# A change to a kernel

A Trainium2 kernel in raw Bass. Each change is traced through the code before it is run; then its result is given, and at the end why.

## The inputs

From the reference program:

~~~python
D_MODEL = 1024
BATCH = 1
SEQ = 512
DEPTH = 2
DEC_BATCH = 8
DEC_SEQ = 1
PAST_LEN = 256
PAGE_SIZE = 128
N_EVEN = (DEPTH + 1) // 2
N_ODD = DEPTH // 2
D_MIX = D_MODEL
H_A = 4
DV_A = D_MIX // 2 // H_A
DK_A = DV_A // 2
GLA_RANK = 16
GLA_TAU = 16.0
H_B = 4
DK_B = D_MIX // 2 // H_B
DV_B = DK_B
CONV_W = 4
H_C = 8
HD_C = D_MIX // 2 // H_C
D_RNN = D_MIX // 2
H_D = 8
BD_D = D_RNN // H_D
RG_C = 8.0
D_FF = ((8 * D_MODEL // 3 + 255) // 256) * 256
CHUNK = 64
Q_BLOCK = 128
EPS = 1e-6
EVEN_SIZES = (H_A * DK_A, H_A * DK_A, H_A * DV_A, H_A * DV_A, GLA_RANK, 3 * H_B * DK_B, H_B * DV_B, H_B, H_B)
ODD_SIZES = (H_C * HD_C, H_C * HD_C, H_C * HD_C, D_RNN, D_RNN)
D_IN_EVEN = sum(EVEN_SIZES)
D_IN_ODD = sum(ODD_SIZES)
kernel_name = 'hybrid_gla_gdn_stickbreak_rglru_macaron_step'
~~~

The reference program's inputs, by name, type and shape:

~~~text
x_prompt: float32 [1, 512, 1024]
x_sample: float32 [8, 1, 1024]
state_gla: float32 [1, 8, 4, 64, 128]
state_gdn: float32 [1, 8, 4, 128, 128]
state_gdn_conv: float32 [1, 8, 3, 1536]
cache_sb_k: float32 [1, 20, 128, 8, 64]
cache_sb_v: float32 [1, 20, 128, 8, 64]
state_rg_h: float32 [1, 8, 512]
state_rg_conv: float32 [1, 8, 3, 512]
page_table: int32 [8, 2]
ln_ffn: float32 [2, 2, 1024]
ffn_w_gate: float32 [2, 2, 1024, 2816]
ffn_w_up: float32 [2, 2, 1024, 2816]
ffn_w_down: float32 [2, 2, 2816, 1024]
ln_mix_e: float32 [1, 1024]
w_in_e: float32 [1, 1024, 3608]
gla_w_gate: float32 [1, 16, 256]
gla_b_gate: float32 [1, 256]
gla_onorm: float32 [1, 128]
gdn_conv_w: float32 [1, 4, 1536]
gdn_a_log: float32 [1, 4]
gdn_dt_bias: float32 [1, 4]
gdn_onorm: float32 [1, 128]
w_out_e: float32 [1, 1024, 1024]
ln_mix_o: float32 [1, 1024]
w_in_o: float32 [1, 1024, 2560]
sb_bias: float32 [1, 8]
rg_conv_w: float32 [1, 4, 512]
rg_conv_b: float32 [1, 512]
rg_w_a: float32 [1, 8, 64, 64]
rg_b_a: float32 [1, 512]
rg_w_x: float32 [1, 8, 64, 64]
rg_b_x: float32 [1, 512]
rg_lambda: float32 [1, 512]
w_out_o: float32 [1, 1024, 1024]
ln_final: float32 [1024]
~~~

## The kernel

This version passes the check below. Parts that the changes do not touch are left out, as marked.

~~~python
from contextlib import ExitStack
import concourse.bass as bass
from concourse import mybir
F32 = mybir.dt.float32
F32R = mybir.dt.float32r
I32 = mybir.dt.int32
ACT = mybir.ActivationFunctionType
ALU = mybir.AluOpType
AX = mybir.AxisListType
P = 128
EPS = 1e-6
GLA_TAU = 16.0
# ... lines 13 to 20 left out
def loop(engine, first, last, body):
    if last - first == 1:
        body(first)
    elif last > first:
        with engine.Fori(first, last) as t:
            body(t)
def build_step(nc, i, o):
# ... lines 28 to 33 left out
    KD, KF = DM // P, FF // P
    NB = TP // P
    LAYERS = i["ln_ffn"].shape[0]
    HB = i["gdn_a_log"].shape[1]
# ... lines 38 to 87 left out
    with ctx:
# ... lines 89 to 92 left out
        ident = sb("ident", [P, P])
# ... lines 94 to 105 left out
        PS = ctx.enter_context(nc.psum_tensor("PS", [P, 8, 512], F32))
        def pair(n):
            return PS[:, 2 * n:2 * n + 2, 0:HALF]
        def two(ap):
            return ap.rearrange("p (a b) -> p a b", a=2)
        def banks(n, m):
            return PS[:, n:n + m, :].rearrange("p a b -> p (a b)")
# ... lines 113 to 157 left out
        masks = sb("masks", [P, 7, P], F32, st)
        keep = sb("keep", [P, P], F32, st)
# ... lines 160 to 193 left out
        after = sb("after", [P, P], F32, st)
        before = sb("before", [P, P], F32, st)
# ... lines 196 to 225 left out
        dif = sb("dif", [P, HB, P], F32, st)
        EG = sb("EG", [P, HB, P], F32, st)
        QKr = sb("QKr", [P, HB, P], F32, st)
        Lt = sb("Lt", [P, HB, P], F32, st)
        DT = sb("DT", [P, HB, P], F32, st)
        Dm = sb("Dm", [P, HB, P], F32, st)
# ... lines 232 to 255 left out
        x_ready, sq_ready, ssum_zero, ssum_added = sem("x_ready"), sem("sq_ready"), sem("ssum_zero"), sem("ssum_added")
        norm_sum, ln_ready, rstd_ready = sem("norm_sum"), sem("ln_ready"), sem("rstd_ready")
        h_hi, h_lo = sem("h_hi"), sem("h_lo")
# ... lines 259 to 272 left out
        (gb_bc, gb_eg, gb_dif, gb_rel, gb_kq, gb_qkr, gb_dt0, gb_lm, gb_dm, gb_kv, gb_ks, gb_vb, gb_d0, gb_d0c, gb_t1, gb_t1c,
         gb_dd, gb_ddc, gb_wt, gb_vn, gb_vnc, gb_o, gb_oc, gb_s, gb_sc, gb_qg, gb_c1, gb_c2) = (
            sem("gb_" + n) for n in ("bc eg dif rel kq qkr dt0 lm dm kv ks vb d0 d0c t1 t1c dd ddc wt vn vnc o oc "
# ... lines 276 to 278 left out
        o_hi, o_lo = sem("o_hi"), sem("o_lo")
# ... lines 280 to 309 left out
                def body(t):
                    for q in range(4):
                        if not (f == 0 and isinstance(t, int) and t == 0 and q < STAGE_SLOTS):
                            unit_free(b + 4 * t + q)
                        load(b + q, (wu if q % 2 else wg)[:, :, bass.ds((2 * t + q // 2) * P, P)])
# ... lines 315 to 320 left out
                def body(t):
                    for q in range(4 * PARTS):
                        unit_free(b + 4 * PARTS * t + q)
                        k = q % PARTS * UNIT
                        n = min(UNIT, KF - k)
                        load(b + q, wd[:, k:k + n, bass.ds((4 * t + q // PARTS) * P, P)], n)
                loop(sp, 0, KD // 4, body)
            def tiles4(b, w, column, first, last):
                def body(t):
                    for q in range(4):
                        unit_free(b + 4 * t + q)
                        load(b + q, w[:, :, bass.ds((4 * (t - first) + q) * P + column, P)])
# ... lines 333 to 362 left out
        def _(pool):
# ... lines 364 to 369 left out
            pool.memset(ident[:], 1.0).then_inc(consts, 1)
# ... lines 371 to 373 left out
            def mix_e():
# ... lines 375 to 385 left out
                pool.memset(masks[:], 0.0).then_inc(e_consts, 1)
                pool.memset(keep[:], 1.0).then_inc(e_consts, 1)
# ... lines 388 to 426 left out
                for c in range(NB):
                    pool.wait_ge(gb_dt0, c + 1)
                    for l in range(LEVELS):
                        m = masks[:, l + 1:l + 2, :].to_broadcast([P, HB, P])
                        pool.tensor_tensor(cut(l), Lt[:], m, ALU.mult).then_inc(gb_lm, 1)
# ... lines 432 to 438 left out
            def mix_o():
# ... lines 440 to 443 left out
                pool.dma_start(sbb[:, 0, :], i["sb_bias"][0:1, :].to_broadcast([P, HC])).then_inc(o_loaded, 16)
# ... lines 445 to 521 left out
        def _(act):
# ... lines 523 to 532 left out
            def square(k, m, slot):
                act.wait_ge(x_ready, KD * k + m + 1)
                if not isinstance(m, int) or m >= 2 or k:
                    act.wait_ge(ssum_added, KD * k + m - 1)
                act.activation(tmp[:, slot, :], tile(xT, m), ACT.Square).then_inc(sq_ready, 1)
                if k < LAST_NORM:
                    act.activation(tile(hh, m), tile(xT, m), ACT.Copy, scale=prm[:, bass.ds(m + NORM_PRM[k], 1)])\
                       .then_inc(h_hi, 1)
            def norm(k):
                act.preload_act_table(ACT.Ln)
                act.wait_ge(norm_sum, k + 1)
                act.activation(two(rstd[:]), pair(3), ACT.Ln, scale=1.0 / DM, bias=EPS)\
# ... lines 545 to 549 left out
            def ffn_in(s, f):
# ... lines 551 to 556 left out
                def body(t):
                    for a in range(2):
                        n = KF * f + 2 * t + a
                        split_ahead(b, 4, t, 2 * a)
                        act.wait_ge(gate_read, n + 1)
                        act.activation(tmp[:, a, :], tmp[:, a, :], ACT.Silu).then_inc(gate_ready, 1)
                        split_ahead(b, 4, t, 2 * a + 1)
                        act.wait_ge(prod_ready, n + 1)
                        act.activation(act_h[:, bass.ds(2 * t + a, 1), :].rearrange("p a b -> p (a b)"),
                                       tmp[:, 2 + a, :], ACT.Copy).then_inc(act_hi, 1)
                body(0)
                loop(act, 1, KF // 2, body)
            def ffn_down(s, f):
                b = FIRST[f"down{f}"]
                def body(t):
                    for a in range(4):
                        for c in range(PARTS):
                            split_ahead(b, 4 * PARTS, t, PARTS * a + c)
                        square(s + 1, 4 * t + a, a % 2)
# ... lines 576 to 578 left out
                else:
                    loop(act, 0, KD // 4, body)
            chain = [0]
            def link(ins):
                chain[0] += 1
                ins.then_inc(act_chain, 1)
                act.wait_ge(act_chain, chain[0])
            def out_proj(s, name):
                b = FIRST[name]
                def body(t):
                    for a in range(4):
                        split_ahead(b, 4, t, a)
                        square(s + 1, 4 * t + a, a % 2)
                loop(act, 0, KD // 4, body)
            def project_e():
# ... lines 594 to 599 left out
                def body(t):
                    for q in range(4):
                        n = 4 * t + q
                        first = isinstance(t, int) and t == 0
                        split_ahead(b + 1, 4, t, q)
                        if not first or q:
                            silu(n - 1, (q + 1) % 2)
                body(0)
                loop(act, 1, QKV // 4, body)
# ... lines 609 to 620 left out
            def softplus_abs(dst, src, bias):
                link(act.activation(dst, src, ACT.Abs, bias=bias))
                link(act.activation(dst, dst, ACT.Exp, scale=-1.0))
# ... lines 624 to 633 left out
            def gla_gates():
                act.wait_ge(gla_z, 1)
                for h in range(HP):
                    softplus_abs(two(tmp[:, h, :]), pair(h), col("gla_b_gate", h)).then_inc(gla_sp, 1)
# ... lines 638 to 641 left out
            def unit_rn(n, scale):
# ... lines 643 to 645 left out
                link(act.activation(two(tmp[:, 2 + n % 2, :]), pair(n % 2), ACT.Ln, scale=scale, bias=EPS))
# ... lines 647 to 653 left out
            def gla_even(c):
                if c:
                    act.wait_ge(ga_vt, c)
                    act.activation(vtA[:].rearrange("p a b -> p (a b)"), banks(2, 1), ACT.Copy).then_inc(ga_vtc, 1)
                    act.wait_ge(ga_att, c)
                    act.activation(attT[:].rearrange("p a b t -> p a (b t)"), PS[:, 0:2, 0:HP * P], ACT.Copy)\
                       .then_inc(ga_attc, 1)
                    act.wait_ge(ga_kdt, c)
                    act.activation(kdtA[:].rearrange("p a b -> p (a b)"), banks(3, 1)[:, 0:HP * P], ACT.Copy)\
# ... lines 663 to 668 left out
            def gla_odd(c):
                if c:
                    act.wait_ge(ga_o, c)
                    act.activation(prE[:, AV:AV + HA, (c - 1) * P:c * P].rearrange("p (h q) t -> p q h t", q=2),
                                   PS[:, 4:6, 0:HP * P].rearrange("p q (h t) -> p q h t", h=HP), ACT.Copy)\
# ... lines 674 to 677 left out
                    act.activation(eA[:], gG[:, :, c * P:(c + 1) * P], ACT.Exp, scale=1.0 / GLA_TAU).then_inc(ga_exp, 1)
            def silu_gates():
                act.wait_ge(pe_read, E_TILES + 1)
                for n in range(AR, E_TILES, 4):
                    act.activation(prE[:, n:n + 4, :], prE[:, n:n + 4, :], ACT.Silu)
            def gdn_decays(c):
                act.wait_ge(gb_dif, c + 1)
                act.activation(dif[:], dif[:], ACT.Exp).then_inc(gb_rel, 1)
                act.activation(colS[:, 0, :], colGB[:, c, 32:32 + HB], ACT.Exp)
# ... lines 687 to 692 stand in the diff
                act.wait_ge(gb_kv, c + 1)
                act.wait_ge(gb_c1, c + 1)
                for h in range(HB):
# ... lines 696 to 703 stand in the diff
                        act.activation(T1[:, HB // 2 * a:HB // 2 * (a + 1), :].rearrange("p h t -> p (h t)"),
                                       banks(4 * a, 1)[:, 0:HB // 2 * P], ACT.Copy).then_inc(gb_t1c, 1)
                    update_products(LEVELS * c + l)
                    if c == 0 and l == 0:
                        silu_gates()
                act.wait_ge(gb_vn, c + 1)
                act.activation(T1[:].rearrange("p a b -> p (a b)"), banks(7, 1), ACT.Copy, scale=-1.0)\
                   .then_inc(gb_vnc, 1)
# ... lines 712 to 714 left out
                act.activation(prE[:, BV:BV + HB, t], banks(4, 1).rearrange("p (h t) -> p h t", h=HB), ACT.Copy)\
                   .then_inc(gb_oc, 1)
            def samples_e():
# ... lines 718 to 722 left out
                act.activation(kqR[:], banks(0, 1)[0:2 * HB * TS, 0:DV], ACT.Copy).then_inc(sa_ksc, 1)
                act.wait_ge(sa_ks, 2)
                act.activation(qaR[:], banks(1, 1)[0:HA * TS, 0:DV], ACT.Copy).then_inc(sa_ksc, 1)
                act.wait_ge(sa_r, 1)
                act.activation(vaR[:].rearrange("p a b -> p (a b)"), banks(1, 1)[0:TS, :], ACT.Copy).then_inc(sa_rc, 1)
                act.wait_ge(sa_r, 2)
                act.activation(vnR[:], banks(0, 1)[0:HB * TS, 0:DV], ACT.Copy).then_inc(sa_rc, 1)
            def update_products(j):
                act.wait_ge(sa_b, j + 1)
                for e in range(2):
# ... lines 733 to 737 left out
                    act.activation(kvS[:, n % 4, :], banks(7 if j % 2 else 3, 1)[:, e * P:(e + 1) * P], ACT.Copy,
                                   scale=prE[:, k, b:b + 1]).then_inc(sa_kv, 1)
            def out_norm_e():
# ... lines 741 to 745 left out
                for n in range(HA + HB + 2):
# ... lines 747 to 750 left out
                    if n >= 2:
                        m = n - 2
                        act.wait_ge(hn_done, 2 * HB + m + 1)
                        act.activation(oE[:, AR + m, :], prE[:, AV + m if m < HA else BV + m - HA, :], ACT.Copy)\
# ... lines 755 to 770 left out
            def rg_gates(m):
                act.wait_ge(rg_z, m + 1)
                act.activation(two(rgR[:, m, :]), pair(2), ACT.Sigmoid, bias=col("rg_b_a", m)).then_inc(rg_sig, 1)
                act.activation(two(rgI[:, m, :]), pair(3), ACT.Sigmoid, bias=col("rg_b_x", m)).then_inc(rg_sig, 1)
# ... lines 775 to 781 left out
            def rg_mult_root(m):
                act.preload_act_table_set(LN_EXP)
                act.wait_ge(rg_m, m + 1)
                link(act.activation(rgR[:, m, :], rgR[:, m, :], ACT.Ln, bias=1e-37))
                act.activation(rgR[:, m, :], rgR[:, m, :], ACT.Exp, scale=0.5).then_inc(rg_mult, 1)
            def rows_o():
                act.wait_ge(rg_od, KR)
                for n in range(NB):
                    act.wait_ge(kv_t, NB + n + 1)
                    act.activation(ktok[:, n, :], banks(4 + n, 1), ACT.Copy).then_inc(k_rows, 1)
                for n, rows in enumerate((1 + TS, TAIL)):
                    act.wait_ge(row_t, 4 + n)
                    act.activation(rowX[0:rows, n, :], banks(3 + n, 1)[0:rows, :], ACT.Copy).then_inc(k_rows, 1)
            def stick():
# ... lines 796 to 798 left out
                for h in range(HC + 2):
                    if h < HC:
# ... lines 801 to 811 left out
                        link(act.activation(skL[:], skL[:], ACT.Exp, scale=-1.0))
# ... lines 813 to 817 left out
                    if h >= 2:
# ... lines 819 to 821 left out
                        act.activation(prO[r, OQ + n // 2, 0:TP], banks(6, 1)[r, :], ACT.Copy).then_inc(sk_oc, 1)
            def samples_o():
# ... lines 824 to 836 left out
                act.activation(prO[:, OQ:OQ + KC, TP:TOK], banks(5, 1)[:, 0:KC * TS].rearrange("p (m b) -> p m b", m=KC),
                               ACT.Copy).then_inc(sm_oc, 1)
# ... lines 839 to 841 left out
                for m in range(KC + KR):
                    act.activation(oO[:, OK + m if m < KC else OX + m - KC, :],
                                   prO[:, OQ + m if m < KC else OY + m - KC, :], ACT.Copy).then_inc(o_hi, 1)
# ... lines 845 to 857 left out
            for m in range(KD):
                act.wait_ge(setup_t, 3 + m)
                act.activation(xT[:, m, 0:TP], banks(m % 4, 1), ACT.Copy).then_inc(x_ready, 1)
# ... lines 861 to 881 left out
            for m in range(KD):
                act.wait_ge(y_t, m + 1)
                act.activation(yrow[:, :, m * P:(m + 1) * P], banks(m % 4, 1).rearrange("p (b n) -> p b n", b=NB), ACT.Copy)\
                   .then_inc(y_row, 1)
            for a in range(2):
                act.activation(ysrow[:, a * 512:(a + 1) * 512], banks(4 + a, 1)[0:TS, :], ACT.Copy).then_inc(y_row, 1)
        @block.vector
        def _(dve):
            def split(b, per, t, q):
# ... lines 891 to 893 left out
                if not isinstance(t, int) or s + per * t >= SPLIT_SLOTS:
                    dve.wait_ge(unit_done, s + per * t - SPLIT_SLOTS + 1)
                dve.tensor_tensor(wlo[:, slot, :], stage[:, s % STAGE_SLOTS, :], whi[:, slot, :].bitcast(F32),
                                  ALU.subtract).then_inc(lo_ready, 1)
            def split_ahead(b, per, t, q):
                if not isinstance(t, int) or b + per * t + q + LOOKAHEAD < UNITS:
# ... lines 900 to 904 left out
            def add_square(k, m, slot):
                dve.wait_ge(sq_ready, KD * k + m + 1)
                dve.wait_ge(ssum_zero, k + 1)
                if not isinstance(m, int) or m or k:
                    dve.wait_ge(ssum_added, KD * k + m)
                dve.tensor_tensor(ssum[:], ssum[:], tmp[:, slot, :], ALU.add).then_inc(ssum_added, 1)
                if k < LAST_NORM:
                    dve.wait_ge(h_hi, KD * k + m + 1)
                    dve.scalar_tensor_tensor(out=tile(hl, m), in0=tile(xT, m), scalar=prm[:, bass.ds(m + NORM_PRM[k], 1)],
                                             in1=tile(hh, m).bitcast(F32), op0=ALU.mult, op1=ALU.subtract)\
# ... lines 915 to 926 left out
            def ffn_in(s, f):
                b = FIRST[f"in{f}"]
                def body(t):
                    for a in range(2):
                        n = KF * f + 2 * t + a
                        first = isinstance(t, int) and t == 0
                        split_ahead(b, 4, t, 2 * a)
                        dve.wait_ge(unit_done, b + 4 * t + 2 * a + 1)
                        if first:
                            dve.wait_ge(rstd_ready, s + 1)
                            dve.wait_ge(ssum_added, KD * (s + 1))
                        else:
                            dve.wait_ge(prod_ready, n - 1)
                        take(two(tmp[:, a, :]), pair(2 * a)).then_inc(gate_read, 1)
                        split_ahead(b, 4, t, 2 * a + 1)
                        dve.wait_ge(unit_done, b + 4 * t + 2 * a + 2)
                        if not first or n >= 2:
                            dve.wait_ge(act_lo, n - 1)
                        take(two(tmp[:, 2 + a, :]), pair(2 * a + 1)).then_inc(up_read, 1)
                        dve.wait_ge(up_read, n + 1)
                        dve.wait_ge(gate_ready, n + 1)
                        dve.tensor_tensor(tmp[:, 2 + a, :], tmp[:, a, :], tmp[:, 2 + a, :], ALU.mult)\
                           .then_inc(prod_ready, 1)
                        dve.wait_ge(act_hi, n + 1)
                        dve.tensor_tensor(tile(act_l, 2 * t + a), tmp[:, 2 + a, :],
                                          tile(act_h, 2 * t + a).bitcast(F32), ALU.subtract).then_inc(act_lo, 1)
                    if first:
                        zero_sum(s + 1)
                body(0)
                loop(dve, 1, KF // 2, body)
            def update(s, m, done, psum, scale):
                dve.wait_ge(unit_done, done)
                x = xT[:, bass.ds(m, 1), :].rearrange("p a (b c) -> p (a b) c", b=2)
                dve.scalar_tensor_tensor(out=x, in0=psum, scalar=scale, in1=x, op0=ALU.mult, op1=ALU.add)\
                   .then_inc(x_ready, 1)
            def ffn_down(s, f):
                b = FIRST[f"down{f}"]
                def body(t):
                    for a in range(4):
                        for c in range(PARTS):
                            split_ahead(b, 4 * PARTS, t, PARTS * a + c)
                        update(s, 4 * t + a, b + 4 * PARTS * t + PARTS * (a + 1), pair(a), 0.5)
                        add_square(s + 1, 4 * t + a, a % 2)
# ... lines 970 to 972 left out
                else:
                    loop(dve, 0, KD // 4, body)
            chain = [0]
            def link(ins):
                chain[0] += 1
                ins.then_inc(dve_chain, 1)
                dve.wait_ge(dve_chain, chain[0])
            def out_proj(s, name):
                b = FIRST[name]
# ... lines 982 to 988 stand in the diff
                def w(k):
                    return prm[:, bass.ds(wcol(k, n), 1)]
                y = tmp[:, slot, :]
                dve.wait_ge(done, step)
                dve.tensor_scalar(y, raw[:, slot, CW - 1:CW - 1 + TOK], w(CW - 1), None, ALU.mult).then_inc(cstep, 1)
                for k in range(CW - 1):
                    dve.wait_ge(cstep, step_n + (1 if k == 0 else 2 * k))
                    dve.scalar_tensor_tensor(out=y[:, 0:TP], in0=raw[:, slot, k:k + TP], scalar=w(k), in1=y[:, 0:TP],
# ... lines 997 to 1004 left out
            def project_e(s):
# ... lines 1006 to 1011 left out
                dve.scalar_tensor_tensor(out=two(small[:]), in0=pair(2)[0:96], scalar=1.0, in1=two(rstd[0:96, :]),
                                         op0=ALU.mult, op1=ALU.mult).then_inc(pe_read, 1)
                def body(t):
                    for q in range(4):
                        n = 4 * t + q
                        split_ahead(b + 1, 4, t, q)
                        dve.wait_ge(unit_done, b + 2 + 4 * t + q)
                        if isinstance(t, int) and t == 0 and q < 2:
                            dve.wait_ge(ssum_added, KD * (s + 1))
                        else:
                            dve.wait_ge(conv_step, 8 * (n - 1))
                            dve.wait_ge(silu_e, n - 1)
                        take(two(rawE[:, q % 2, CW - 1:CW - 1 + TOK]), pair(q)).then_inc(pe_read, 1)
                        conv(n, q % 2, rawE, histG, lambda k, n: PRM["gdn_conv_w"] + k * QKV + n, tailE,
                             pe_read, n + 2, None, 8 * n, conv_step)
                body(0)
                zero_sum(s + 1)
                loop(dve, 1, QKV // 4, body)
                for n in range(QKV, E_TILES):
                    split_ahead(b + 1, 4, 0, n)
                    dve.wait_ge(unit_done, b + 2 + n)
                    take(two(prE[:, n, :]), pair(tile_pair(n)), DKA ** -0.5 if n < AK else 1.0).then_inc(pe_read, 1)
# ... lines 1034 to 1042 left out
            def gdn_gates():
# ... lines 1044 to 1047 left out
                link(dve.tensor_scalar(small[r, :], small[r, :], gdnp[r, 0:1], 0.0, ALU.add, ALU.max))
                g = tmp[r, 3, :]
                link(dve.tensor_tensor(g, g, small[r, :], ALU.add))
                link(dve.tensor_scalar(g, g, gdnp[r, 2:3], -1.0, ALU.mult, ALU.mult))
# ... lines 1052 to 1056 left out
            def gla_gates():
                dve.wait_ge(silu_e, QKV)
                for h in range(HP):
                    dve.wait_ge(gla_sp, h + 1)
                    link(dve.tensor_scalar(two(tmp[:, 2 + h, :]), pair(h), col("gla_b_gate", h), 0.0, ALU.add, ALU.min))
                    dve.tensor_tensor(tmp[:, 2 + h, :], tmp[:, 2 + h, :], tmp[:, h, :], ALU.subtract).then_inc(gla_r, 1)
# ... lines 1063 to 1081 left out
            def gla_even(c):
# ... lines 1083 to 1090 left out
                for h in range(HP):
                    for j in range(4):
                        mid = gG[:, h, c * P + 32 * j + 15:c * P + 32 * j + 16]
                        dve.tensor_scalar(dq[:, h, j, :], gG[:, h, t], mid, lim, ALU.subtract, ALU.min)
                        dve.tensor_scalar(dkA[:, h, 32 * j:32 * j + 32], gG[:, h, c * P + 32 * j:c * P + 32 * j + 32],
                                          mid, -lim, ALU.subtract, ALU.max)
                    end = gG[:, h, c * P + P - 1:c * P + P]
                    last = dve.tensor_scalar(kdA[:, h, :], gG[:, h, t], end, None, ALU.subtract)
                last.then_inc(ga_dif, 1)
            def gla_odd(c):
                if c:
                    dve.wait_ge(ga_s, c)
                    for h in range(HP):
                        last = dve.scalar_tensor_tensor(out=stA[:, h, :], in0=stA[:, h, :], scalar=eA[:, h, P - 1:P],
# ... lines 1105 to 1114 left out
                for h in range(HP):
                    q = prE[:, AQ + h:AQ + h + 1, t]
                    k = prE[:, AK + h, t]
                    dve.tensor_tensor(dq[:, h], dq[:, h], q.to_broadcast([P, 4, P]), ALU.mult)
                    dve.tensor_tensor(dkA[:, h, :], dkA[:, h, :], k, ALU.mult).then_inc(ga_fac2, 1)
                    dve.tensor_tensor(kdA[:, h, :], kdA[:, h, :], k, ALU.mult)
                    dve.tensor_tensor(qgA[:, h, :], eA[:, h, :], prE[:, AQ + h, t], ALU.mult).then_inc(ga_fac2, 1)
            def over(m):
                return m.rearrange("p (a t) -> p a t", a=1)
            def gdn_decays(c):
                G = banks(0, 1).rearrange("p (h t) -> p h t", h=HB)
                dve.wait_ge(gb_bc, c + 1)
                for h in range(HB):
                    dve.tensor_scalar(dif[:, h, :], G[:, h, :], colGB[:, c, 32 + h:33 + h], 0.0, ALU.subtract, ALU.min)
# ... lines 1129 to 1149 stand in the diff
                    last = dve.tensor_scalar(vbB[:, h, :], bank(5)[:, h, :], beta[:, h:h + 1], None, ALU.mult)
                link(last)
                dve.wait_ge(gb_wt, c + 1)
                for h in range(HB):
                    last = dve.scalar_tensor_tensor(out=vbB[:, h, :], in0=bank(7)[:, h, :], scalar=colS[:, 1, h:h + 1],
                                                    in1=vbB[:, h, :], op0=ALU.mult, op1=ALU.subtract)
                last.then_inc(gb_vb, 1)
                dve.wait_ge(gb_eg, c + 1)
                dve.tensor_tensor(qgB[:], EG[:], prE[:, BQ:BQ + HB, t], ALU.mult).then_inc(gb_qg, 1)
                n2 = HB // 2
                for l in range(1, 7):
                    e = 12 * c + 2 * (l - 1)
                    for a in range(2):
                        hs = slice(n2 * a, n2 * (a + 1))
                        dve.wait_ge(gb_dd, e + a + 1)
                        if l < 6:
                            part = banks(4 * a + 1, 1)[:, 0:n2 * P].rearrange("p (h t) -> p h t", h=n2)
                            dve.tensor_tensor(Dm[:, hs, :], Dm[:, hs, :], part, ALU.subtract).then_inc(gb_dm, 1)
                        part = banks(4 * a + 2, 1)[:, 0:n2 * P].rearrange("p (h t) -> p h t", h=n2)
                        dve.tensor_tensor(DT[:, hs, :], DT[:, hs, :], part, ALU.subtract).then_inc(gb_ddc, 1)
# ... lines 1170 to 1173 left out
                for h in range(HB):
                    last = dve.scalar_tensor_tensor(out=stB[:, h, :], in0=stB[:, h, :], scalar=EG[:, h, P - 1:P],
                                                    in1=bank(5)[:, h, :], op0=ALU.mult, op1=ALU.add)
                last.then_inc(gb_sc, 1)
            def samples_e():
# ... lines 1179 to 1190 left out
                link(dve.tensor_tensor(eaS[:], egA[:], qa, ALU.mult))
# ... lines 1192 to 1196 left out
                link(last)
# ... lines 1198 to 1204 left out
                link(dve.tensor_tensor(vnS[:], heads(turned[:, 0:R]), egS[:], ALU.mult))
                link(dve.tensor_tensor(vnS[:], v, vnS[:], ALU.subtract))
# ... lines 1207 to 1210 left out
                link(dve.tensor_tensor(v, heads(turned[:, R:2 * R]), egS[:], ALU.mult))
                dve.tensor_tensor(v, v, qkS[:], ALU.add).then_inc(sa_o, 1)
                dve.wait_ge(sa_r, 1)
                for par in range(2):
                    va = prE[:, AV + par:AV + HA:2, s]
                    link(dve.tensor_tensor(va, heads(banks(4 + par, 1)[:, 0:R2], HP), va, ALU.mult))
                    last = dve.tensor_tensor(va, heads(turned[:, 2 * R + par * R2:2 * R + (par + 1) * R2], HP), va, ALU.add)
# ... lines 1218 to 1229 left out
            def out_norm_e():
                for n in range(HA + HB + 1):
                    if n < HA + HB:
# ... lines 1233 to 1235 left out
                        link(dve.scalar_tensor_tensor(out=y, in0=y, scalar=col("gla_onorm" if n < HA else "gdn_onorm"),
                                                      in1=tmp[:, 2 + n % 2, :], op0=ALU.mult, op1=ALU.mult))
                        dve.tensor_tensor(y, y, g, ALU.mult).then_inc(hn_done, 1)
                    if n:
# ... lines 1240 to 1242 left out
                        dve.tensor_tensor(oE[:, at, :], prE[:, at, :], oE[:, AR + m, :].bitcast(F32), ALU.subtract)\
                           .then_inc(o_lo, 1)
            def project_o(s):
                b = FIRST["mix_o0"]
                for n in range(O_TILES):
# ... lines 1248 to 1257 left out
                    if n >= KR:
                        take(two(prO[:, n, :]), pair(n % 4 if n < 2 * KR else n % 2),
                             HDC ** -0.5 if OQ <= n < OK else 1.0).then_inc(po_read, 1)
                    else:
# ... lines 1262 to 1264 left out
                        take(two(rawO[:, n % 2, CW - 1:CW - 1 + TOK]), pair(n % 4)).then_inc(po_read, 1)
                        conv(n, n % 2, rawO, histR, lambda k, n: PRM["rg_conv_w"] + k * KR + n, tailO,
                             po_read, n + 1, None, 8 * n, conv_step_o)
                    if n == KR + 1:
# ... lines 1269 to 1271 left out
                        link(dve.tensor_scalar(cc[:, 3, :], lam, -1.0, 0.0, ALU.mult, ALU.max))
                        dve.wait_ge(rg_c1, 1)
                        link(dve.tensor_tensor(cc[:, 3, :], cc[:, 3, :], cc[:, 2, :], ALU.add))
# ... lines 1275 to 1278 left out
            def rg_gelu_arg(m):
# ... lines 1280 to 1283 left out
                link(dve.tensor_tensor(u, y, y, ALU.mult))
                link(dve.tensor_scalar(u, u, 0.044715, 1.0, ALU.mult, ALU.add))
                dve.tensor_tensor(u, u, y, ALU.mult).then_inc(rg_u, 1)
            def rg_mult_square(m):
                dve.wait_ge(rg_a, 3 * m + 3)
                link(dve.tensor_tensor(rgR[:, m, :], rgA[:, m, :], rgA[:, m, :], ALU.mult))
# ... lines 1290 to 1294 left out
                link(dve.tensor_tensor(rgI[:, m, :], rgI[:, m, :], prO[:, OX + m, :], ALU.mult))
            def rg_scan(m):
                x, b, a = prO[:, OX + m, :], rgR[:, m, :], rgA[:, m, :]
                dve.wait_ge(rg_mult, m + 1)
                link(dve.tensor_tensor(b, b, rgI[:, m, :], ALU.mult))
                dve.memset(a[:, 0:1], 0.0)
                link(dve.tensor_copy(b[:, 0:1], rgI[:, m, 0:1]))
# ... lines 1302 to 1314 left out
            def stick():
                def mask(buf, a):
                    for at, _ in SCORE:
                        last = dve.tensor_tensor(buf[:, a, at:at + P], buf[:, a, at:at + P], before[:], ALU.mult)
                    return last
                dve.wait_ge(o_consts, 5)
                for h in range(HC + 1):
# ... lines 1322 to 1326 left out
                    if h < HC:
                        a = h % 2
                        dve.wait_ge(sk_ln, h + 1)
                        link(dve.tensor_tensor(skX[:, a, :], skX[:, a, :], skL[:], ALU.add))
                        dve.tensor_tensor(skY[:, h % 3, :], skY[:, h % 3, :], skL[:], ALU.add)
                        link(mask(skX, a))
# ... lines 1333 to 1336 left out
                        link(dve.tensor_tensor(skR[:, w1 + P:], x2[:, P:], x3, ALU.add))
# ... lines 1338 to 1342 left out
            def sample_scores(b):
                dve.wait_ge(sm_q, b + 1)
                dve.wait_ge(page_loaded[b % 4], 16 * PAGES * (b // 4 + 1))
                for p in range(PAGES):
                    link(dve.tensor_tensor(kq[:], pages[:, b % 4, p, :], banks(7, 1), ALU.mult))
                    last = dve.tensor_reduce(smS[:, 0, p, b, :], kq[:].rearrange("p (h d) -> p h d", h=HC), AX.X, ALU.add)
                    if p < PAGES - 1:
                        link(last)
                last.then_inc(sm_kq, 1)
                dve.wait_ge(sm_kq, b + 1)
            def samples_o():
# ... lines 1354 to 1356 left out
                bias = sbb[:, 0:1, :].to_broadcast([P, PAGES * TS, HC])
# ... lines 1358 to 1361 left out
                link(dve.tensor_scalar(z, z, 0.0, None, ALU.max))
                dve.tensor_tensor(w, w, sp, ALU.subtract)
# ... lines 1364 to 1366 left out
                dve.tensor_tensor(w.rearrange("p a b h -> p (a b h)"), w.rearrange("p a b h -> p (a b h)"), acc,
                                  ALU.subtract).then_inc(sm_step, 1)
# ... lines 1369 to 1371 left out
                dve.tensor_tensor(smO[:].rearrange("p (h d) -> p h d", h=HC),
                                  banks(4, 1)[0:rows, :].rearrange("p (h d) -> p h d", h=HC),
                                  own[:].rearrange("p (h a) -> p h a", a=1).to_broadcast([rows, HC, HDC]), ALU.mult)\
                   .then_inc(sm_step, 1)
                for m in range(KC + KR):
                    dve.wait_ge(o_hi, O_PARTS + m + 1)
                    at, high = (OQ + m, OK + m) if m < KC else (OY + m - KC, OX + m - KC)
                    dve.tensor_tensor(oO[:, at, :], prO[:, at, :], oO[:, high, :].bitcast(F32), ALU.subtract)\
                       .then_inc(o_lo, 1)
# ... lines 1381 to 1420 left out
        def _(pe):
            def unit(s, number, rhs_hi, rhs_lo, tiles, psum, start, stop, ready=None):
                slot = s % SPLIT_SLOTS
                pe.wait_ge(lo_ready, number + 1)
                for k in range(tiles):
                    if ready is not None:
                        ready(k)
                    hi, lo = (w[:, slot, k * P:(k + 1) * P] for w in (whi, wlo))
                    for w, x in ((hi, rhs_hi), (hi, rhs_lo), (lo, rhs_hi)):
                        for half in range(2):
                            last = w is lo and k == tiles - 1
                            mm = pe.matmul(psum[:, half, :], w, x(k)[:, half * HALF:(half + 1) * HALF],
                                           start=start and k == 0 and w is hi and x is rhs_hi, stop=stop and last)
                mm.then_inc(unit_done, 1)
# ... lines 1435 to 1438 left out
            def norm(k):
# ... lines 1440 to 1442 left out
                for half in range(2):
                    mm = pe.matmul(pair(3)[:, half, :], ones[:], ssum[:, half * HALF:(half + 1) * HALF],
                                   start=True, stop=True)
                mm.then_inc(norm_sum, 1)
            def ffn_in(s, f):
                b = FIRST[f"in{f}"]
                def body(t):
                    peeled = isinstance(t, int) and t == 0
                    for a in range(2):
                        n = KF * f + 2 * t + a
                        for up in range(2):
                            q = 2 * a + up
                            if not peeled:
# ... lines 1456 to 1461 stand in the diff
                                norm(s)
                body(0)
                loop(pe, 1, KF // 2, body)
            def ffn_down(s, f):
                b = FIRST[f"down{f}"]
                def body(t):
                    for a in range(4):
                        pe.wait_ge(x_ready, KD * (s + 1) + 4 * t + a - 3)
                        pe.wait_ge(up_read, KF * (f + 1) - 1 + a // 2)
                        for c in range(PARTS):
                            k0 = UNIT * c
                            n = min(UNIT, KF - k0)
                            pe.wait_ge(act_lo, KF * f + k0 + n)
                            q = PARTS * a + c
                            unit(b + q, b + 4 * PARTS * t + q, lambda k: act_h[:, k0 + k, :],
                                 lambda k: act_l[:, k0 + k, :], n, pair(a), c == 0, c == PARTS - 1)
                loop(pe, 0, KD // 4, body)
            def project(s, b, tiles, read, extra):
                def body(t):
                    peeled = isinstance(t, int) and t == 0
                    for q in range(4):
                        if not peeled:
                            pe.wait_ge(read, 4 * t + q - 3 + extra)
                        elif q == 2:
                            pe.wait_ge(read, extra)
                        elif q == 3:
                            pe.wait_ge(ln_ready, s + 1)
                        unit(b + q, b + 4 * t + q, h_hi_tile, h_lo_tile, KD, pair(q), True, True,
                             (lambda k: pe.wait_ge(h_lo, KD * s + k + 1)) if peeled and q == 0 else None)
                        if peeled and q == 0:
                            norm(s)
                body(0)
# ... lines 1494 to 1505 stand in the diff
                project(s, b + 1, QKV, pe_read, 1)
                gates_e()
                for n in range(QKV, E_TILES):
                    pe.wait_ge(pe_read, n + 1 if n >= GLA_AT + 2 else n)
                    unit(b + 1 + n, b + 1 + n, h_hi_tile, h_lo_tile, KD, pair(tile_pair(n)), True, True)
                    if L2_AT <= n < L2_AT + HB:
                        for m in range(2):
                            unit_sum(2 * (n - L2_AT) + m)
# ... lines 1514 to 1521 left out
            def gates_e():
                pe.wait_ge(e_loaded, 64)
                pe.wait_ge(pe_read, QKV + 1)
                for h in range(HP):
                    for half in range(2):
                        mm = mm1(pair(h)[:, half, :], wgate[:, h * P:(h + 1) * P],
                                 small[0:RANK, half * HALF:(half + 1) * HALF])
                mm.then_inc(gla_z, 1)
            def unit_sum(n):
# ... lines 1531 to 1533 left out
                for half in range(2):
                    mm = mm1(pair(n % 2)[:, half, :], ones[:], tmp[:, n % 2, half * HALF:(half + 1) * HALF])
                mm.then_inc(hn_sum, 1)
            def turned_e():
                pe.wait_ge(gates, 2)
                pe.wait_ge(pe_read, E_TILES + 1)
                for c in range(NB):
                    mm = turn(banks(7, 1)[:, c * 96:(c + 1) * 96], small[:, c * P:(c + 1) * P], 96)
# ... lines 1542 to 1544 left out
                for n in range(QKV):
                    mm = turn(banks(4 + n // 4, 1)[0:TAIL, n % 4 * P:(n % 4 + 1) * P], tailE[:, n, :], P)
# ... lines 1547 to 1549 left out
            def gla_scores(c):
# ... lines 1551 to 1556 left out
                for h in range(HA):
                    mm = turn(banks(2, 1)[:, h * P:(h + 1) * P], prE[:, AV + h, t], P)
# ... lines 1559 to 1567 left out
                for h in range(HP):
                    mm = turn(banks(3, 1)[:, h * P:(h + 1) * P], kdA[:, h, :], P)
# ... lines 1570 to 1588 left out
            def row_of(r, width=P):
                def of(rows):
                    return ident[0:rows, r:r + 1].to_broadcast([rows, width])
                return of
            def gdn_starts(c):
                t = slice(c * P, (c + 1) * P)
                bank = lambda n, h: banks(n, 1)[:, h * P:(h + 1) * P]
                for h in range(HB):
                    mm1(bank(0, h), row_of(32 + h)(96), small[:, t])
                    mm = mm1(bank(1, h), row_of(64 + h)(96), small[:, t])
                mm.then_inc(gb_bc, 1)
                for h in range(HB):
                    mm1(bank(2, h), prE[:, BK + h, t], prE[:, BK + h, t])
                    mm = mm1(bank(3, h), prE[:, BK + h, t], prE[:, BQ + h, t])
                mm.then_inc(gb_kq, 1)
            def gdn(c):
# ... lines 1605 to 1610 stand in the diff
                for h in range(HB):
                    turn(bank(4, h), prE[:, BK + h, t], P)
                    mm = turn(bank(5, h), prE[:, BV + h, t], P)
                mm.then_inc(gb_kv, 1)
# ... lines 1615 to 1628 stand in the diff
                        if l > 1:
                            pe.wait_ge(gb_dm, 10 * c + 2 * (l - 2) + a + 1)
                        pe.wait_ge(gb_lm, LEVELS * c + l)
                        for j in range(n2):
# ... lines 1633 to 1638 stand in the diff
                        if l > 1:
                            pe.wait_ge(gb_ddc, e + a - 1)
                        for j in range(n2):
                            h = n2 * a + j
                            if l < 6:
                                mm1(bank(4 * a + 1, j), DT[:, h, :], T1[:, h, :])
                            mm = mm1(bank(4 * a + 2, j), T1[:, h, :], DT[:, h, :])
                        mm.then_inc(gb_dd, 1)
                pe.wait_ge(gb_ddc, 12 * (c + 1))
                pe.wait_ge(sa_kv, 2 * LEVELS * (c + 1))
                for h in range(HB):
                    mm = mm1(bank(7, h), DT[:, h, :], vbB[:, h, :])
                mm.then_inc(gb_vn, 1)
# ... lines 1652 to 1654 left out
                for h in range(HB):
                    pe.matmul(bank(4, h), stB[:, h, :], qgB[:, h, :], start=True, stop=False)
                    if h == 0:
                        pe.wait_ge(gb_vnc, c + 1)
                    mm = pe.matmul(bank(4, h), T1[:, h, :], QKr[:, h, :], start=False, stop=True)
                mm.then_inc(gb_o, 1)
                for h in range(HB):
                    mm = mm1(bank(5, h), kdB[:, h, :], T1[:, h, :])
                mm.then_inc(gb_s, 1)
            def samples_e():
# ... lines 1665 to 1689 left out
                turn(banks(2, 1)[:, 0:2 * R], kqR[:], 2 * R)
                turn(banks(2, 1)[:, 2 * R:2 * R + HA * TS], qaR[:], HA * TS).then_inc(sa_kst, 1)
                for h in range(HA):
                    mm = turn(banks(1, 1)[0:TS, h * P:(h + 1) * P], prE[:, AV + h, TP:TOK], P)
                mm.then_inc(sa_r, 1)
                pe.wait_ge(sa_vn, 1)
                turn(banks(0, 1)[0:R, 0:DV], vnS[:].rearrange("p h b -> p (h b)"), P).then_inc(sa_r, 1)
            def update_rows(j):
# ... lines 1698 to 1700 left out
                if j < STEPS_A:
                    for q in range(2):
                        mm = mm1(out[q * DKA:(q + 1) * DKA, 0:HP * P], ident[0:TS, j:j + 1].to_broadcast([TS, DKA]),
# ... lines 1704 to 1713 left out
            def project_o(s):
                b = FIRST["mix_o0"]
                for n in range(O_TILES):
                    early = n < 2 * KR
                    if n >= 2 * KR and (n - 2 * KR) % 3 == 0:
# ... lines 1719 to 1724 left out
                        for a in range(2):
                            for half in range(2):
                                mm = mm1(pair(2 + a)[:, half, :], wrg[:, a, m, :],
# ... lines 1728 to 1737 left out
                    unit(b + n, b + n, h_hi_tile, h_lo_tile, KD, pair(n % 4 if early else n % 2), True, True,
                         (lambda k: pe.wait_ge(h_lo, KD * s + k + 1)) if n == 0 else None)
            def rows_o():
                pe.wait_ge(po_read, O_TILES)
                pe.wait_ge(rg_sig, 2 * KR)
                for tiles, at in ((OV, 0), (OK, 4)):
                    for c in range(NB):
                        for m in range(KC):
                            mm = turn(banks(at + c, 1)[:, m * P:(m + 1) * P], prO[:, tiles + m, c * P:(c + 1) * P], P)
                        mm.then_inc(kv_t, 1)
                for n, tiles in enumerate((OQ, OK, OV)):
                    pe.wait_ge(v_rows, n + 1)
                    for m in range(KC):
                        mm = turn(banks(n, 1)[0:TS, m * P:(m + 1) * P], prO[:, tiles + m, TP:TOK], P)
# ... lines 1752 to 1754 left out
                for m in range(KR):
                    mm = turn(banks(3, 1)[0:1 + TS, m * P:(m + 1) * P], prO[:, OX + m, TP - 1:TOK], P)
                mm.then_inc(row_t, 1)
                pe.wait_ge(k_rows, 1)
                for m in range(KR):
                    mm = turn(banks(4, 1)[0:TAIL, m * P:(m + 1) * P], tailO[:, m, :], P)
# ... lines 1761 to 1823 left out
            def turn(dst, src, n):
                return pe.transpose(dst, src, ident[0:n, 0:n])
# ... lines 1826 to 1828 left out
            turn(banks(5, 1)[:, NA:NPRM], prow_b[:], NPRM - NA).then_inc(setup_t, 1)
# ... lines 1830 to 1833 left out
            for m in range(KD):
                if m >= 4:
                    pe.wait_ge(x_ready, m - 3)
# ... lines 1837 to 1848 left out
            pe.wait_ge(x_ready, KD)
# ... lines 1850 to 1893 left out
def kernel(**inputs):
# ... lines 1895 to 1900 left out
    for name, value in inputs.items():
        a = _np.ascontiguousarray(value)
        arrays[f"in_{name}"] = a
        ins[name] = nc.dram_tensor(f"in_{name}", a.shape, _mybir.dt.from_np(a.dtype), kind="ExternalInput").ap()
# ... lines 1905 to 1910 left out
~~~

## The check

Each version is built for the chip and then run in the instruction-level simulator with its race detector on. The run must end, and the outputs must be finite and agree with the reference within bounds. A version can fail by a data race, a semaphore race, a deadlock, NaN or inf, wrong values, a read of memory that it has not written, or a refusal by the build. The simulator fills memory that was never written with NaN and refuses most reads of bytes that still belong to an earlier tile. The race detector takes semaphore waits and drains, with what follows from them, as order. Queue order serves between TensorE's matmuls and transposes, except in the row-tile case below; on another engine it does not order a compute instruction's write after an earlier compute instruction's read, whatever the distance. It also counts as data races, when nothing orders them, two engines on one PSUM bank and 32-partition quadrant, reads included; two matmuls from different row tiles of one tiling mode into one bank and quadrant; and two Pool instructions in which different Q7 cores both read or both write the same 16 partitions, the cores being counted from each operand's start partition. A wait on an engine's compute instruction covers its earlier compute instructions. Most reads of SBUF or PSUM bytes last written under another tensor's name are refused, padding included.

## Change 1, to the kernel above

~~~diff
--- before.py
+++ after.py
@@ -687,6 +687,8 @@
                 act.activation(colS[:, 3, :], colS[:, 2, :], ACT.Exp).then_inc(gb_c1, 1)
             def gdn(c):
                 t = slice(c * P, (c + 1) * P)
+                act.wait_ge(gb_d0, c + 1)
+                act.activation(Dm[:].rearrange("p a b -> p (a b)"), banks(6, 1), ACT.Copy).then_inc(gb_d0c, 1)
                 if c:
                     act.wait_ge(gb_sc, c)
                 act.activation(EG[:].rearrange("p a b -> p (a b)"), banks(0, 1), ACT.Exp).then_inc(gb_eg, 1)
@@ -696,8 +698,6 @@
                     kt = banks(4, 1)[:, h * P:(h + 1) * P]
                     last = act.activation(kdB[:, h, :], kt, ACT.Copy, scale=colS[:, 3, h:h + 1])
                 last.then_inc(gb_ks, 1)
-                act.wait_ge(gb_d0, c + 1)
-                act.activation(Dm[:].rearrange("p a b -> p (a b)"), banks(3, 1), ACT.Copy).then_inc(gb_d0c, 1)
                 for l in range(LEVELS):
                     for a in range(2):
                         act.wait_ge(gb_t1, 2 * (LEVELS * c + l) + a + 1)
@@ -982,7 +982,7 @@
                 def body(t):
                     for a in range(4):
                         split_ahead(b, 4, t, a)
-                        update(s, 4 * t + a, b + 4 * t + a + 1, pair(a), 1.0)
+                        update(s, 4 * t + a, b + 4 * t + a + 1, pair((a + 2) % 4), 1.0)
                         add_square(s + 1, 4 * t + a, a % 2)
                 loop(dve, 0, KD // 4, body)
             def conv(n, slot, raw, hist, wcol, tail, done, step, per, step_n, cstep):
@@ -1129,21 +1129,23 @@
                 dve.tensor_tensor(colS[:, 2, :], G[:, :, P - 1], colGB[:, c, 32:32 + HB], ALU.subtract).then_inc(gb_dif, 1)
                 dve.tensor_tensor(Lt[:], banks(1, 1).rearrange("p (h t) -> p h t", h=HB),
                                   over(strict[:]).to_broadcast([P, HB, P]), ALU.mult)
+                dve.wait_ge(gb_rel, c + 1)
+                link(dve.tensor_tensor(dif[:], dif[:], over(keep[:]).to_broadcast([P, HB, P]), ALU.mult))
+                dve.wait_ge(gb_kq, c + 1)
+                link(dve.tensor_tensor(Dm[:], banks(2, 1).rearrange("p (h t) -> p h t", h=HB), dif[:], ALU.mult))
+                link(dve.tensor_tensor(Lt[:], Lt[:], Dm[:], ALU.mult))
+                if c:
+                    dve.wait_ge(gb_vn, c)
+                link(dve.tensor_tensor(DT[:], Lt[:], over(masks[:, 0, :]).to_broadcast([P, HB, P]), ALU.mult))
+                dve.tensor_tensor(DT[:], over(ident[:]).to_broadcast([P, HB, P]), DT[:], ALU.subtract).then_inc(gb_dt0, 1)
             def gdn(c):
                 t = slice(c * P, (c + 1) * P)
                 bank = lambda n: banks(n, 1).rearrange("p (h t) -> p h t", h=HB)
                 beta = colGB[:, c, 64:64 + HB]
                 dve.wait_ge(gb_c1, c + 1)
                 dve.tensor_tensor(colS[:, 1, :], colS[:, 0, :], beta, ALU.mult).then_inc(gb_c2, 1)
-                dve.wait_ge(gb_rel, c + 1)
-                link(dve.tensor_tensor(dif[:], dif[:], over(keep[:]).to_broadcast([P, HB, P]), ALU.mult))
-                dve.wait_ge(gb_kq, c + 1)
-                link(dve.tensor_tensor(Dm[:], bank(2), dif[:], ALU.mult))
-                link(dve.tensor_tensor(Lt[:], Lt[:], Dm[:], ALU.mult))
                 if c:
                     dve.wait_ge(gb_o, c)
-                link(dve.tensor_tensor(DT[:], Lt[:], over(masks[:, 0, :]).to_broadcast([P, HB, P]), ALU.mult))
-                dve.tensor_tensor(DT[:], over(ident[:]).to_broadcast([P, HB, P]), DT[:], ALU.subtract).then_inc(gb_dt0, 1)
                 dve.tensor_tensor(QKr[:], bank(3), dif[:], ALU.mult).then_inc(gb_qkr, 1)
                 dve.wait_ge(gb_kv, c + 1)
                 for h in range(HB):
@@ -1456,6 +1458,8 @@
                                 pe.wait_ge(up_read if up else gate_read, n - 1)
                             if peeled and q == 3:
                                 pe.wait_ge(ln_ready, s + 1)
+                            if peeled and q == 0:
+                                pe.wait_ge(x_ready, KD * (s + 1) - 1)
                             unit(b + q, b + 4 * t + q, h_hi_tile, h_lo_tile, KD, pair(q), True, True,
                                  (lambda k: pe.wait_ge(h_lo, KD * s + k + 1)) if peeled and q == 0 else None)
                             if peeled and q == 0:
@@ -1494,12 +1498,13 @@
                 loop(pe, 1, tiles // 4, body)
             def out_proj(s, name, parts, hi, lo):
                 b = FIRST[name]
-                pe.wait_ge(o_lo, parts)
                 def body(t):
                     for a in range(4):
                         pe.wait_ge(x_ready, KD * (s + 1) + 4 * t + a - 3)
-                        unit(b + a, b + 4 * t + a, hi, lo, KD, pair(a), True, True)
-                loop(pe, 0, KD // 4, body)
+                        unit(b + a, b + 4 * t + a, hi, lo, KD, pair((a + 2) % 4), True, True,
+                             (lambda k: pe.wait_ge(o_lo, parts - KD + k + 1)) if isinstance(t, int) and a + t == 0 else None)
+                body(0)
+                loop(pe, 1, KD // 4, body)
             def project_e(s):
                 b = FIRST["mix_e0"]
                 unit(b, b, h_hi_tile, h_lo_tile, KD, pair(2), True, True, lambda k: pe.wait_ge(h_lo, KD * s + k + 1))
@@ -1605,6 +1610,10 @@
                 t = slice(c * P, (c + 1) * P)
                 n2 = HB // 2
                 bank = lambda n, h: banks(n, 1)[:, h * P:(h + 1) * P]
+                pe.wait_ge(gb_dt0, c + 1)
+                for h in range(HB):
+                    mm = turn(bank(6, h), DT[:, h, :], P)
+                mm.then_inc(gb_d0, 1)
                 if c:
                     pe.wait_ge(gb_oc, c)
                     pe.wait_ge(gb_sc, c)
@@ -1615,14 +1624,9 @@
                 for h in range(HB):
                     mm = mm1(bank(7, h), prE[:, BK + h, t], stB[:, h, :])
                 mm.then_inc(gb_wt, 1)
-                pe.wait_ge(gb_dt0, c + 1)
-                pe.wait_ge(gb_qkr, c + 1)
-                for h in range(HB):
-                    mm = turn(bank(3, h), DT[:, h, :], P)
-                mm.then_inc(gb_d0, 1)
                 pe.wait_ge(gb_d0c, c + 1)
+                pe.wait_ge(gb_eg, c + 1)
                 pe.wait_ge(gb_ks, c + 1)
-                pe.wait_ge(gb_vb, c + 1)
                 for l in range(1, 7):
                     e = 12 * c + 2 * (l - 1)
                     for a in range(2):
@@ -1633,6 +1637,9 @@
                             h = n2 * a + j
                             mm = mm1(bank(4 * a, j), cut(l - 1)[:, h, :], Dm[:, h, :])
                         mm.then_inc(gb_t1, 1)
+                    if l == 1:
+                        pe.wait_ge(gb_qkr, c + 1)
+                        pe.wait_ge(gb_vb, c + 1)
                     update_rows(LEVELS * c + l - 1)
                     for a in range(2):
                         pe.wait_ge(gb_t1c, e + a + 1)
~~~

### Trace

1. Hunks, in order.
- ACT `gdn(c)`: the copy into `Dm` (wait `gb_d0`, increment `gb_d0c`) moves to the front and reads bank 6, not bank 3.
- DVE `out_proj`: `update` reads `pair((a + 2) % 4)`.
- DVE `gdn_decays`/`gdn`: the `dif*keep`, `Dm`, `Lt` and `DT` work with `gb_dt0` moves into `gdn_decays`. `DT` is now guarded by `gb_vn >= c`. The wait `gb_o >= c` stays before `QKr`.
- PE `ffn_in`: adds the wait `x_ready >= KD*(s+1)-1` before unit 0.
- PE `out_proj`: `wait_ge(o_lo, parts)` becomes a wait per k in the first unit. Pairs rotate by two, and body 0 is peeled.
- PE `gdn`: the transpose of `DT` moves to the front, into bank 6. The waits on `gb_qkr` and `gb_vb` move behind the first l=1 products, and a `gb_eg` wait is added.

2. Can the pairs of `out_proj` disagree? PE writes pairs 2,3,0,1 for a=0..3 and DVE reads the same expression. With KD=8, m runs 0..7. Tile m reuses the pair of tile m-4, and `pe.wait_ge(x_ready, KD * (s + 1) + 4 * t + a - 3)` asks for update m-4. At m=4 that is KD*(s+1)+1, which is update 0. At m=7 it is +4, update 3. The counts match.

3. Do tiles 0 to 3 meet old readers of their pairs? Tile 0 writes banks 4 and 5 after only the first `o_lo` wait. `parts` is 8 or 16 from the counts (8 tiles per mixer, and DVE waits `o_hi` from `O_PARTS + m + 1`), so the wait is for first+k+1, k=0..7. In the odd mixer, bank 4 is read by DVE in the `smO` product, ahead of its `o_lo` loop. Bank 5 is read by ACT (`sm_oc`) ahead of its `o_hi` copies, and each `o_lo` waits for `o_hi`. Both readers are covered. In the even mixer, DVE reads `banks(4 + par, 1)` in `samples_e`. The caller's order is left out, but `out_norm_e` reuses pairs 0 and 1 for `unit_sum`, and rotating to pair 2 keeps the first tile off those banks. Tiles 1 to 3 come after k=7 of unit 0, hence after all `o_lo`.

4. Are the operands of the k-th products written? `ready(k)` runs before the products of k. The high part comes from ACT, and `o_lo` follows DVE's wait on `o_hi`. In the odd mixer m<KC takes `OK+m`/`OQ+m` and then the rest; the PE lambdas are left out, so their k order is not visible. A matching order is the natural one. `loop(pe, 1, 2)` calls `body(1)` with an int, where `a + t == 0` is false, and a symbolic t fails `isinstance` first. The build is unaffected.

5. What does `ffn_in` meet after the rotation? Pair 0 was last used at a=2, t=1, tile 6. Its update brings `x_ready` to KD*(s+1)-1, exactly the new wait. Pair 1 held tile 7. Unit 0 waits `h_lo` to KD*s+8, issued by DVE after update 7, so q=1 is safe. `norm(s)` writes pair 3, last used by tile 5. At s=0 the wait is 7 of the 8 ACT increments. After `ffn_down`, pair 0 held tile 4, which is also covered. No cycle arises, because DVE's updates do not wait for the next block.

6. Does `gdn_decays` wait for something that comes later? DVE waits `gb_rel` (ACT's first act after `gb_dif`, which DVE has already given), then `gb_kq`, which PE gives in `gdn_starts` straight after `gb_bc` with no wait. `gb_vn >= c` comes from PE `gdn(c-1)`. At c=1 that needs DVE's `gb_ddc` of chunk 0. `gdn_starts(1)` writes banks 0 to 3, which `gdn(0)` uses, so it must follow `gdn(0)`'s last use of them. No deadlock shows.

7. Are the early writes free of old readers? `Dm` was last read by PE in the l=6 `gb_t1` products, and DVE waited for the l=6 `gb_dd` behind them. `Lt` was read by Pool for six levels; PE waited `gb_lm` before each product, so the same `gb_dd` covers it. `DT` was last read by the `gb_vn` products, and `gb_vn >= c` closes that. Pool's `cut(l)` buffers were read in `gb_t1` products, which finished before; whether `cut` shares bytes with another buffer is left out. `QKr` and `vbB` still follow `gb_o`.

8. Is `Dm` ordered between DVE and ACT? DVE writes it, links, reads it into `Lt`, links, then makes `DT` and `gb_dt0`. PE transposes, `gb_d0` follows, and ACT writes. PE reads after `gb_d0c`. The chain is whole.

9. Bank by bank in PE `gdn(c)`. Bank 6: in chunk c-1 it is product bank `4*1+2`, read by DVE, and PE waited `gb_ddc >= 12*c`. ACT's copy ends at `gb_d0c`, waited before l=1, whose second phase writes bank 6 again. Bank 0: DVE reads precede `gb_dt0`; ACT's `EG` read is closed by the new `gb_eg` wait. Bank 4: ACT's `kdB` reads are closed by `gb_ks`. Those are the only banks of the first l=1 products.

10. Then come `gb_qkr` and `gb_vb`. `update_rows(6c)` has even j and writes bank 3, read by DVE for `QKr`: closed. Banks 1 and 2 were read by DVE before `gb_dt0`. Bank 5 was read for `vbB` before `gb_vb`. Bank 7, for odd j at l=2, was also read before `gb_vb`.

11. Could the delayed waits make a cycle? PE gives `gb_d0`, then `gb_kv` and `gb_wt`. ACT takes `gb_d0`, `gb_sc >= c`, gives `gb_eg`, takes `gb_kv`, gives `gb_ks`. DVE gives `gb_qkr`, takes `gb_kv` and `gb_wt`, gives `gb_vb`. ACT then serves `gb_t1`, and its `T1` write still follows `gb_sc`. Every wait points backwards.

12. Who used bank 6 before the first transpose? The tail rows in `turned_e` use banks 4 to 6 and are read in left-out lines. The GLA state sum behind `ga_s` also has a left-out bank. If DVE read bank 6 in `gla_odd` between `gdn_decays` and `gdn`, the earlier `gb_dt0` would no longer cover that read. The caller is left out. PE `gdn` writes banks 4 and 5 with no wait at c=0 apart from `gb_dt0`, and wrote them with none before the change. GLA's readers there (`ga_o`, banks 4 and 5) must therefore be waited for before `gdn`, outside it. That suggests GLA is already drained, though it does not prove it for bank 6.

13. Are `keep`, `masks` and `ident` ready in `gdn_decays`? They come from Pool under `e_consts` and `consts`. The function already used `strict`, and no DVE wait on `e_consts` or `consts` is printed. Operands are legal: every DVE instruction has at most one PSUM input, and ACT copies fp32 from PSUM to SBUF.

14. Weighing: the printed edges close every moved access. The riskiest new access is the transpose into bank 6 at the head of `gdn`, closed for later chunks by `pe.wait_ge(gb_ddc, 12 * (c + 1))` and open for chunk 0 through left-out lines. The forecast is a pass, with a data race on bank 6 as the likeliest alternative.

Verdict before the run: it passes the check (chance of passing: 79 in 100).

### Result

The version passed the check.

## Why change 1 passed

A near version failed with a data race:

~~~text
PsumBankConflict: PSUM bank conflict (core 0): PE WRITE(PS) and the earlier DVE READ(PS) both use PSUM bank 0, partitions 0-31, and nothing orders them: the earlier instruction is DVE instruction #817 and engine PE is only synchronized with DVE instructions through #812.
[cut]
~~~

From that version to this one:

~~~diff
--- before.py
+++ after.py
@@ -1459,4 +1459,6 @@
                             if peeled and q == 3:
                                 pe.wait_ge(ln_ready, s + 1)
+                            if peeled and q == 0:
+                                pe.wait_ge(x_ready, KD * (s + 1) - 1)
                             unit(b + q, b + 4 * t + q, h_hi_tile, h_lo_tile, KD, pair(q), True, True,
                                  (lambda k: pe.wait_ge(h_lo, KD * s + k + 1)) if peeled and q == 0 else None)
~~~

The easiest place to break is the hand-over from `out_proj` to `ffn_in`. With `pair((a + 2) % 4)`, pair 0 (banks 0 and 1) holds tiles 2 and 6, so DVE's last read of it is the update of tile 6. `ffn_in` writes pair 0 first, and before its first product `h_lo` asks only for tile 0. PE's last own wait, before tile 7, reaches update 3.

`pe.wait_ge(x_ready, KD * (s + 1) - 1)` closes this. Counted with the s of `ffn_in`, it is the seventh of the eight increments, the update of tile 6. Pair 1 holds tile 7 and is written after all eight `h_lo` waits.

The near version lacks only this wait, and its message names PE's write and DVE's read of bank 0. Likely, #817 is the update of tile 6 and #812 the split in tile 5's turn, known through `lo_ready`. Four instructions per tile put the read five later, which implies a lookahead of three units; its value is not printed. Such a split covers update 4, the last reader of pair 0 in the passing kernel, where tile 4 used it.

The deciding rule is the check's: two engines on one bank and quadrant need an order. The PSUM page says such a collision is a hardware error.

The trace in hindsight. The forecast was right. Step 5 decided it: it placed tile 6 in pair 0, matched the new wait to that update, and covered pair 1 through the eighth `h_lo` and pair 3 through tile 5. It did not say what protected pair 0 before the rotation. Steps 3, 4, 7, 12 and 13 rested partly on left-out lines: the callers' order, the PE lambdas' tile order, `cut`, the bank of the GLA state sum, and what orders DVE after the constants. The pass settles these doubts for the simulator, bank 6 at the head of `gdn` among them; it does not show which hidden lines order them.

To carry over. When a change rotates which PSUM pair each tile uses, find the new last reader of the pair that the next phase writes first, and check that a wait made before that phase's first product reaches this read.
